# A change to a kernel

A Trainium2 kernel in Tile. Each change is traced through the code before it is run; then its result is given, and at the end why.

## The inputs

From the reference program:

~~~python
D_MODEL = 1024
BATCH = 1
SEQ = 256
DEPTH = 1
DEC_BATCH = 1
DEC_SEQ = 2048
PAST_LEN = 128
EPS = 1e-6
CHUNK = 64
GLA_HEADS = 4
GLA_DK = 32
GLA_DV = 64
GLA_RANK = 16
GLA_GATE_NORM = 16.0
GLA_QK = GLA_HEADS * GLA_DK
GLA_V = GLA_HEADS * GLA_DV
GLA_COLS = 2 * GLA_QK + 2 * GLA_V + 2 * GLA_RANK
RWKV_HEADS = 4
RWKV_HD = 64
RWKV_W = RWKV_HEADS * RWKV_HD
RWKV_W_RANK = 64
RWKV_A_RANK = 64
RWKV_G_RANK = 128
RWKV_LN_EPS = 64e-5
RWKV_COLS = 3 * RWKV_W + 2 * RWKV_W_RANK + 2 * RWKV_A_RANK + RWKV_G_RANK
SSD_HEADS = 8
SSD_HD = 64
SSD_INNER = SSD_HEADS * SSD_HD
SSD_STATE = 128
SSD_GROUPS = 2
SSD_CONV = 5
SSD_CONV_CH = SSD_INNER + 2 * SSD_GROUPS * SSD_STATE
SSD_COLS = SSD_INNER + SSD_CONV_CH + 2 * SSD_HEADS
D_MIX = GLA_V + RWKV_W + SSD_INNER
D_IN = GLA_COLS + RWKV_COLS + SSD_COLS
D_FF = -(-8 * D_MODEL // (3 * 256)) * 256
kernel_name = 'hybrid_gla_rwkv7_ssd_bidir_encoder'
~~~

## The kernel

This version passes the check below. Parts that the changes do not touch are left out, as marked.

~~~python
from contextlib import ExitStack
import numpy as np
import concourse.bass as bass
import concourse.tile as tile
# ... lines 5 to 11 stand in the diff
DRAM = bass.MemoryType.DRAM
P = 128
D = 1024
KD = D // P
DFF = 2816
FT = DFF // P
TB = 256
GS = 512
EPS = 1e-6
EM05 = float(np.exp(-0.5))
G_Q, G_K, G_V, G_G, G_A = 0, 128, 256, 512, 768
R0 = 800
S_Z, S_X, S_DT = 1952, 2464, 3488
def constants():
    a = np.arange(128)
    c = np.arange(64)
    ident = np.eye(128, dtype=np.float32)
    le = (a[:, None] <= a[None, :]).astype(np.float32)
    ge = (a[:, None] >= a[None, :]).astype(np.float32)
    gt = (a[:, None] > a[None, :]).astype(np.float32)
    lt = (a[:, None] < a[None, :]).astype(np.float32)
    blk = (a[:, None] // 64 == a[None, :] // 64).astype(np.float32)
    ones = np.ones((128, 128), np.float32)
    j, t = c[:, None], c[None, :]
# ... lines 36 to 49 stand in the diff
        off += x.shape[1]
    ci, iwhere, ioff = [], {}, 0
# ... lines 52 to 66 stand in the diff
class Encoder:
    def __init__(self, ctx, tc, ins, y_prompt, y_sample):
        self.ctx, self.tc, self.nc, self.ins = ctx, tc, tc.nc, ins
        self.Lp, self.Ls = ins["x_prompt"].shape[1], ins["x_sample"].shape[1]
        self.NT = self.Lp + self.Ls
        self.NB = self.NT // TB
        self.yp, self.ys = y_prompt, y_sample
        self.flip = 0
        pool = lambda n, b, **k: ctx.enter_context(tc.tile_pool(name=n, bufs=b, **k))
        self.cp = pool("const", 1)
        self.wp = pool("weights", 2)
        self.hp = pool("dense", 1)
        self.mp = pool("mix", 1)
        self.dps = pool("dps", 3, space=PSUM)
# ... lines 81 to 83 left out
        self.dr = pool("dram", 1, space=DRAM)
    def tt(self, out, a, b, op, eng=None):
        (eng or self.nc.vector).tensor_tensor(out=out, in0=a, in1=b, op=op)
    def ts(self, out, a, s1, s2=None, op0=ALU.mult, op1=ALU.add, eng=None):
        e = eng or self.nc.vector
        if s2 is None:
            e.tensor_scalar(out=out, in0=a, scalar1=s1, scalar2=None, op0=op0)
        else:
            e.tensor_scalar(out=out, in0=a, scalar1=s1, scalar2=s2, op0=op0, op1=op1)
    def stt(self, out, a, s, b, op0, op1, eng=None):
        (eng or self.nc.vector).scalar_tensor_tensor(out=out, in0=a, scalar=s, in1=b, op0=op0, op1=op1)
    def act(self, out, in_, f, **k):
        self.nc.scalar.activation(out=out, in_=in_, func=f, **k)
    def copy(self, out, in_, eng):
        if eng == "a":
            self.nc.scalar.activation(out=out, in_=in_, func=AF.Copy)
        elif eng == "p":
            self.nc.gpsimd.tensor_copy(out=out, in_=in_)
        else:
            self.nc.vector.tensor_copy(out=out, in_=in_)
# ... lines 104 to 112 stand in the diff
    def m(self, shape, tag, dt=F32, bufs=1):
        if tag in self.SLOT:
            tag, bufs = self.SLOT[tag], 1
        self.uid = getattr(self, "uid", 0) + 1
        return self.mp.tile(shape, dt, tag=tag, name=f"{tag}_{self.uid}", bufs=bufs)
    def ps(self, pool, tag):
        self.uid = getattr(self, "uid", 0) + 1
        return pool.tile([P, 512], F32, tag=tag, name=f"{tag}_{self.uid}")
    def bc(self, ap, axis, n):
        a = ap.unsqueeze(axis)
        s = list(a.shape)
        s[axis] = n
        return a.to_broadcast(s)
    def setup(self):
# ... lines 127 to 133 stand in the diff
        def col(name, ap, n, scale=None):
            t = cp.tile([P, n], F32, name=name)
            with nc.allow_non_contiguous_dma(reason="parameters by channel"):
                nc.gpsimd.dma_start(out=t[:], in_=ap)
            return t
        def row(name, ap, n):
            t = cp.tile([P, n], F32, name=name)
            nc.gpsimd.dma_start(out=t[:], in_=ap.partition_broadcast(P))
# ... lines 142 to 147 stand in the diff
        self.ts(self.hmu[:], self.mu[:], 0.5)
        w0 = col("w0", ins["rwkv_w0"][0].rearrange("d (t p) -> p (d t)", p=P), 4)
        a0 = col("a0", ins["rwkv_a0"][0].rearrange("d (t p) -> p (d t)", p=P), 4)
        self.hw0 = cp.tile([P, 4], F32, name="hw0")
        self.ts(self.hw0[:], w0[:], 0.5)
        self.ha0 = cp.tile([P, 4], F32, name="ha0")
        self.ts(self.ha0[:], a0[:], 0.5)
# ... lines 155 to 175 left out
        cw = cp.tile([P, 8, 5], F32, name="cw")
        with nc.allow_non_contiguous_dma(reason="parameters by channel"):
            for k in range(5):
                nc.gpsimd.dma_start(out=cw[:, :, k], in_=ins["ssd_conv_w"][0, k].rearrange("(t p) -> p t", p=P))
        self.cw = cp.tile([P, 8, 5], F32, name="cwh")
# ... lines 181 to 195 left out
        self.k1, self.keps = const(1.0, "k1"), const(EPS, "keps")
# ... lines 197 to 200 left out
        self.m128 = cp.tile([P, 2, 128], F32, name="m128")
        nc.vector.memset(self.m128[:], 1.0)
        nc.vector.memset(self.m128[:, :, 0:1], 0.0)
        dr = lambda s, n: self.dr.tile(s, F32, name=n, tag=n)
        self.d_rk = dr([P, 9, self.NT], "d_rk")
        self.d_xb = dr([P, 8, self.NT], "d_xb")
# ... lines 207 to 213 stand in the diff
        self.q_g = [dr([P, 902], f"q_g{b}") for b in range(self.NB)]
        self.q_s = [dr([P, 1296], f"q_s{c}") for c in range(2 * self.NB)]
    def seq(self, b):
        return (0, self.Lp) if b * TB < self.Lp else (self.Lp, self.NT)
    def xrow(self, t):
        if t < self.Lp:
            return self.ins["x_prompt"][0, t:t + P, :], self.yp[0, t:t + P, :]
        t -= self.Lp
        return self.ins["x_sample"][0, t:t + P, :], self.ys[0, t:t + P, :]
    def panel(self, srcs, kt):
        n = sum(w for _, w in srcs)
# ... lines 225 to 315 stand in the diff
        o = a0 - (b * TB - h)
        self.nc.sync.dma_start(out=t[:, :, o:o + a1 - a0], in_=dram[:, :n, a0:a1])
        if o:
            self.nc.gpsimd.memset(t[:, :, 0:o], 0.0)
        e = o + a1 - a0
        if e < TB + 2 * h:
            self.nc.gpsimd.memset(t[:, :, e:TB + 2 * h], 0.0)
    def rwkv_prep(self, b):
        nc = self.nc
        p = self.m([P, 9, 260], "b9")
        pv = p[:, :, 0:258]
# ... lines 327 to 338 left out
        for dst, up, src, bias in ((sw, self.wup, 6, self.hw0), (sa, self.aup, 7, self.ha0)):
# ... lines 340 to 345 left out
        gO = self.m([P, 3, 2, 256], "qo")
        ps = self.ps(self.sps, "s")
# ... lines 348 to 352 left out
        cs = self.m([P, 16, 64], "b4c")
# ... lines 354 to 359 left out
        kn, sq = self.m([P, 2, 256], "b2a"), self.m([P, 2, 256], "b2b")
# ... lines 361 to 363 left out
        ps = self.ps(self.sps, "s")
# ... lines 365 to 373 left out
        for d in range(2):
            self.tt(kd[:, 2 * d:2 * d + 2], kd[:, 2 * d:2 * d + 2], k, ALU.mult)
            self.stt(sa[:, 2 * d:2 * d + 2], sa[:, 2 * d:2 * d + 2], -1.0, kn[:], ALU.mult, ALU.mult)
        for t in range(2):
            self.stt(sq[:, t], r[:, t], self.rk[:, t:t + 1], k[:, t], ALU.mult, ALU.mult)
        ps = self.ps(self.sps, "s")
        for t in range(2):
# ... lines 381 to 391 stand in the diff
            else:
                ea, er, eb = en[:, :, 1:65], en[:, :, 0:64], ep[:, :, 0:64]
            self.tt(AR[:, :, 0], c4(kn[:]), ea, ALU.mult)
# ... lines 395 to 403 stand in the diff
        for c in range(4):
            for t in range(2):
                self.nc.tensor.transpose(ps[c // 2][0:64, (c % 2) * 256 + t * P:(c % 2) * 256 + (t + 1) * P],
                                         v[:, t, 64 * c:64 * c + 64], self.c["ident"])
# ... lines 408 to 422 stand in the diff
                for cc in range(2):
                    for t in range(2):
                        o = (2 * cc + t) * P
# ... lines 426 to 432 stand in the diff
            ps = self.ps(self.sps, "s")
            for c in range(4):
                for t in range(2):
                    o = (2 * c + t) * 64
# ... lines 437 to 448 stand in the diff
                for e in range(2):
                    h = slice(64 * e, 64 * e + 64)
# ... lines 451 to 465 stand in the diff
            wt = WT[:, :, c:c + 1].to_broadcast([P, 2, 64])
            if d == 1:
                S2 = self.m([P, 2, 64], "S", bufs=4)
                self.tt(S2[:], S, wt, ALU.mult)
                S = S2[:]
            Z = self.ps(self.cps, "c")[:, 0:128].rearrange("p (t n) -> p t n", t=2)
# ... lines 472 to 486 left out
            N = self.ps(self.cps, "c")[:, 0:128].rearrange("p (t n) -> p t n", t=2)
# ... lines 488 to 496 left out
            Sn = self.m([P, 2, 64], "S", bufs=4)
# ... lines 498 to 500 left out
            S = Sn[:]
        return Yv, S
    def gla_a(self, b, S):
        nc = self.nc
        p = self.m([P, 5, 256], "gp")
        t0 = b * TB
# ... lines 507 to 510 left out
        ps = self.ps(self.sps, "s")
        pv = ps[:].rearrange("p (d n) -> p d n", d=2)
# ... lines 513 to 521 left out
        cs = self.m([P, 4, 128], "g2c")
        for d in range(2):
            self.scan(cs[:, 2 * d:2 * d + 2], self.m128, la[:, d])
        qg = self.m([P, 902], "qg")
# ... lines 526 to 551 left out
        for c in range(2):
            cc = slice(c * P, (c + 1) * P)
            pf, pb = self.ps(self.sps, "s"), self.ps(self.sps, "s")
            qx = []
# ... lines 556 to 564 left out
                nc.tensor.transpose(tp[:, d * P:(d + 1) * P], kd[:, d, cc], self.c["ident"])
            kt = self.m([P, 2, 128], "gkt")
# ... lines 567 to 577 left out
            up = self.ps(self.sps, "s")
# ... lines 579 to 584 left out
            Sn = self.m([P, 64], "gS", bufs=3)
            self.stt(Sn[:], up[:, 0:64], lm[:, c:c + 1], Se[:], ALU.mult, ALU.add)
            S = Sn[:]
        nc.scalar.dma_start(out=self.q_g[b][:], in_=qg[:])
        return S
    def gla_b(self, b, S):
        nc = self.nc
        qg = self.m([P, 902], "qgb")
        nc.sync.dma_start(out=qg[:], in_=self.q_g[b][:])
        gt = self.m([P, 2, 256], "ggt")
        nc.sync.dma_start(out=gt[:], in_=self.d_gl[:, 2:4, b * TB:b * TB + TB])
        o = qg[:, 0:512].rearrange("p (t n) -> p t n", t=2)
        for c in (1, 0):
            cc = slice(c * P, (c + 1) * P)
            Sm = self.m([P, 64], "gSm", bufs=2)
# ... lines 600 to 606 stand in the diff
                self.mm(Ov[64 * e:64 * e + 64, t], Sm[:], qx[:, h])
            self.tt(o[:, :, cc], Ov, o[:, :, cc], ALU.add)
            Se = self.m([P, 64], "gSe", bufs=2)
            self.ts(Se[:], S, qg[:, 898 + c:899 + c], eng=nc.gpsimd)
# ... lines 611 to 617 stand in the diff
            self.mm(ps[:, t * 256:(t + 1) * 256], self.c["blk"], sq[:, t])
        fl = sq[:].rearrange("p t n -> p (t n)")
        self.act(fl, ps[:], AF.Ln, scale=1.0 / 64, bias=self.keps[:])
        self.act(fl, fl, AF.Exp, scale=-0.5)
        self.act(gt[:], gt[:], AF.Silu)
        self.stt(sq[:], sq[:], self.gnorm[:], o, ALU.mult, ALU.mult)
        self.tt(sq[:], sq[:], gt[:], ALU.mult)
        return sq[:], S
    def ssd_a(self, b, S):
# ... lines 627 to 634 left out
        xc = x[:, :, 0:256]
        self.act(xc, y, AF.Tanh)
        self.stt(xc.opt() if False else xc, xc, 1.0, y, ALU.add, ALU.mult)
        dr = self.m([48, 256], "sdr")
        nc.sync.dma_start(out=dr[32:48, :], in_=self.d_gl[32:48, 4, b * TB:b * TB + TB])
        ps = self.ps(self.sps, "s")
# ... lines 641 to 658 left out
        self.tt(da[:], dt[:], self.bc(self.A[:], 1, 2), ALU.mult)
        dd = self.m([P, 2, 8], "s6")
        self.tt(dd[:], dt[:, :, 0:8], dt[:, :, 8:16], ALU.subtract)
        for c in range(2):
            cc = slice(c * P, (c + 1) * P)
            S = self.ssd_chunk(b, c, cc, xc, dt, da, dd, S)
# ... lines 665 to 671 stand in the diff
        xs = self.m([P, 8, 64], "sxs")
        self.copy(xs[:].rearrange("p h n -> p (h n)"), ps[:], "a")
        ps = self.ps(self.sps, "s")
        for g in range(2):
            nc.tensor.transpose(ps[:, g * P:(g + 1) * P], xc[:, 4 + g, cc], self.c["ident"])
        Bt = self.m([P, 2, 128], "sBt")
        self.copy(Bt[:].rearrange("p g n -> p (g n)"), ps[:, 0:256], "a")
        ps = self.ps(self.sps, "s")
# ... lines 680 to 685 left out
        ex = self.m([P, 48], "sex")
# ... lines 687 to 695 left out
        for g in range(2):
            hs = slice(4 * g, 4 * g + 4)
            wp = self.ps(self.sps, "s")
# ... lines 699 to 712 left out
        yo = self.ps(self.sps, "s")
        for g in range(2):
            self.mm(yo[:, g * 256:(g + 1) * 256], xc[:, 6 + g, cc], S[:, 4 * g:4 * g + 4].rearrange("p h n -> p (h n)"))
        yv = qs[:, 0:512].rearrange("p (h n) -> p h n", h=8)
        self.tt(yv, yo[:].rearrange("p (h n) -> p h n", h=8), self.bc(ex[:, 0:8], 2, 64), ALU.mult)
        self.tt(qs[:, 0:512], yd[:], qs[:, 0:512], ALU.add)
        xd = self.m([P, 8, 64], "sxd")
# ... lines 720 to 727 stand in the diff
            self.tt(xu[:], xs[:], self.bc(cu[:, 8 * d:8 * d + 8], 2, 64), ALU.mult, nc.gpsimd if d else None)
            up = self.ps(self.sps, "s")
# ... lines 730 to 752 stand in the diff
        self.tt(tv, tv, qs[:, 0:512], ALU.add)
        self.tt(tv, tv, z[:], ALU.mult)
        ss = self.m([P, 1], "sss")
        self.act(z[:], tv, AF.Square, accum_out=ss[:])
# ... lines 757 to 768 stand in the diff
        return {"r": self.zeros([P, 2, 64], "S"), "g": self.zeros([P, 64], "gS"), "s": self.zeros([P, 8, 64], "sS")}
    def pass_a(self, b, st):
        q, UV, gO = self.rwkv_prep(b)
        loc = self.rwkv_local(q, 0)
        Y, st["r"] = self.rwkv_chain(0, q, UV, loc, st["r"])
        self.copy(gO[:, 0], Y, "a")
        self.nc.scalar.dma_start(out=self.q_o[b][:], in_=gO[:].rearrange("p a t n -> p (a t n)"))
        st["s"] = self.ssd_a(b, st["s"])
        st["g"] = self.gla_a(b, st["g"])
# ... lines 778 to 788 stand in the diff
        gO = self.m([P, 3, 2, 256], "qo")
        nc.sync.dma_start(out=gO[:].rearrange("p a t n -> p (a t n)"), in_=self.q_o[b][:])
        loc = self.rwkv_local(q, 1)
        Y, st["r"] = self.rwkv_chain(1, q, UV, loc, st["r"])
        y = gO[:, 0]
        self.tt(y, Y, y, ALU.add)
        ps = self.ps(self.sps, "s")
        for t in range(2):
            self.mm(ps[:, t * 256:(t + 1) * 256], self.c["blk"], y[:, t])
        p2 = lambda a: a.rearrange("p (t n) -> p t n", t=2)
        self.stt(y, p2(ps[:]), -1.0 / 64, y, ALU.mult, ALU.add)
        sq = self.m([P, 2, 256], "b2a")
        self.tt(sq[:], y, y, ALU.mult, nc.gpsimd)
        ps = self.ps(self.sps, "s")
        for t in range(2):
            self.mm(ps[:, t * 256:(t + 1) * 256], self.c["blk"], sq[:, t])
        fl = sq[:].rearrange("p t n -> p (t n)")
        self.act(fl, ps[:], AF.Ln, scale=1.0 / 64, bias=self.kgn[:])
        self.act(fl, fl, AF.Exp, scale=-0.5)
        self.tt(y, y, sq[:], ALU.mult)
        for t in range(2):
            self.stt(y[:, t], y[:, t], self.lng[:, t:t + 1], gO[:, 1, t], ALU.mult, ALU.add)
            self.stt(y[:, t], y[:, t], self.lnb[:, t:t + 1], gO[:, 2, t], ALU.add, ALU.mult)
        put(2, 2, y, oc)
        og, st["g"] = self.gla_b(b, st["g"])
        put(0, 2, og, oc)
        for c in (1, 0):
            tv, st["s"] = self.ssd_b(b, c, st["s"])
# ... lines 817 to 895 stand in the diff
                if need > end or (need == end and need != hi):
                    break
                if done * TB == lo:
# ... lines 899 to 910 stand in the diff
        "ssd_D", "ssd_norm", "norm_ffn", "ffn_gate", "ffn_up", "ffn_down", "final_norm"]
def build(inputs):
    from concourse import bacc
    nc = bacc.Bacc("TRN2", target_bir_lowering=False, num_devices=1)
    arrays, ins = {}, {}
    for name in _INS + ["cf", "ci"]:
        a = np.ascontiguousarray({"cf": CF, "ci": CI}[name] if name in ("cf", "ci") else inputs[name])
        arrays[f"in_{name}"] = a
        ins[name] = nc.dram_tensor(f"in_{name}", a.shape, mybir.dt.from_np(a.dtype), kind="ExternalInput").ap()
# ... lines 920 to 929 left out
~~~

## The check

Each version is built for the chip and then run in the instruction-level simulator with its race detector on. The run must end, and the outputs must be finite and agree with the reference within bounds. A version can fail by a data race, a semaphore race, a deadlock, NaN or inf, wrong values, a read of memory that it has not written, or a refusal by the build. The simulator fills memory that was never written with NaN and refuses most reads of bytes that still belong to an earlier tile. Tile gives a tile its slot at its first write; tiles of one tag take their slots in the order in which the code first writes them, while other ready work may be reordered; a deadlock over slots is found when the kernel is built.

## Change 1, to the kernel above

~~~diff
--- before.py
+++ after.py
@@ -5,7 +5,8 @@
 from concourse import mybir
 F32 = mybir.dt.float32
 F32R = mybir.dt.float32r
-I32 = mybir.dt.int32
+BF16 = mybir.dt.bfloat16
+I8 = mybir.dt.int8
 AF = mybir.ActivationFunctionType
 ALU = mybir.AluOpType
 PSUM = bass.MemoryType.PSUM
@@ -36,14 +37,12 @@
     no = np.zeros((64, 64), bool)
     mf = np.block([[no, j <= t], [j < t, j <= t]]).astype(np.float32)
     mb = np.block([[no, j >= t], [j > t, j > t]]).astype(np.float32)
-    mnf = np.tile(j < t, (2, 1)).astype(np.float32)
-    mnb = np.tile(j > t, (2, 1)).astype(np.float32)
     hm = (a[:, None] // 32 == np.arange(4)[None, :]).astype(np.float32)
     m2f = np.tile((j + 1 == t) & (t % 2 == 1), (2, 1)).astype(np.float32)
     m2b = np.tile((t + 1 == j) & (j % 2 == 1), (2, 1)).astype(np.float32)
     i64 = np.tile(np.eye(64, dtype=np.float32), (2, 1))
-    cf = [ident, le, ge, gt, lt, blk, ones, mf, mb, mnf, mnb, m2f, m2b, i64, hm]
-    names = ["ident", "le", "ge", "gt", "lt", "blk", "ones", "mf", "mb", "mnf", "mnb", "m2f", "m2b", "i64", "hm"]
+    cf = [ident, le, ge, gt, lt, blk, ones, mf, mb, m2f, m2b, i64, hm]
+    names = ["ident", "le", "ge", "gt", "lt", "blk", "ones", "mf", "mb", "m2f", "m2b", "i64", "hm"]
     where, off = {}, 0
     for n, x in zip(names, cf):
         where[n] = (off, x.shape[1])
@@ -52,15 +51,15 @@
     for b in (2, 4, 8, 16):
         low = (j // (2 * b) == t // (2 * b)) & ((j // b) % 2 == 1) & ((t // b) % 2 == 0)
         for n, x in ((f"t{b}f", low), (f"t{b}b", low.T)):
-            ci.append(np.tile(x, (2, 1)).astype(np.int32))
+            ci.append(np.tile(x, (2, 1)).astype(np.int8))
             iwhere[n] = (ioff, 64)
             ioff += 64
     low = (j >= 32) & (t < 32)
     for n, x in (("w32f", low.T), ("w32b", low)):
-        ci.append(np.tile(x, (2, 1)).astype(np.int32))
+        ci.append(np.tile(x, (2, 1)).astype(np.int8))
         iwhere[n] = (ioff, 64)
         ioff += 64
-    ci.append(gt.astype(np.int32))
+    ci.append(gt.astype(np.int8))
     iwhere["gt"] = (ioff, 128)
     return np.concatenate(cf, 1), where, np.concatenate(ci, 1), iwhere
 CF, CF_AT, CI, CI_AT = constants()
@@ -104,9 +103,10 @@
     def mm(self, out, lhsT, rhs, start=True, stop=True, tp=None):
         self.nc.tensor.matmul(out, lhsT=lhsT, rhs=rhs, start=start, stop=stop, tile_position=tp)
     SLOT = {"gp": "b9", "av0": "b9", "av1": "b9x", "acc0": "b4a", "acc1": "b4b", "acc2": "b4c", "acc3": "b4d", "gate": "b4e",
-            "sG": "b4a", "srh0": "b4b", "srh1": "b4c", "sE": "b4d", "sxu": "b4e",
+            "sG": "b4a", "srh0": "b4b", "srh1": "b4c", "sE": "b4d", "sxu": "b4e", "sxd": "b2b",
             "g2a": "b4a", "g2b": "b4b", "g2c": "b4c", "g2d": "b4d", "g2a2": "b4a", "g2b2": "b4b", "g2e": "b4e", "g2f": "b2a",
-            "gP": "b2b", "sxd": "b2b", "gqx0": "b9x", "gqx1": "pk", "pk0": "pk", "pk1": "pk", "qgb": "qg", "ggt": "gv", "qsb": "qs", "sz": "sxs", "mT": "gv"}
+            "gP": "b4c", "gqx0": "b9x", "gqx1": "b4d", "gqxb": "b2b", "gsq": "b2a",
+            "qgb": "qg", "ggt": "gv", "qsb": "qs", "sz": "sxs", "TX": "BK", "N": "b2a", "sBt": "gkt", "sC": "scb"}
     def scan(self, out, mask, x):
         self.nc.vector.tensor_tensor_scan(out=out.rearrange("p a b -> p (a b)"), data0=mask[:].rearrange("p a b -> p (a b)"),
                                           data1=x, initial=0.0, op0=ALU.mult, op1=ALU.add)
@@ -127,7 +127,7 @@
         nc, ins, cp = self.nc, self.ins, self.cp
         cf = cp.tile([P, CF.shape[1]], F32, name="cf")
         nc.sync.dma_start(out=cf[:], in_=ins["cf"])
-        ci = cp.tile([P, CI.shape[1]], I32, name="ci")
+        ci = cp.tile([P, CI.shape[1]], I8, name="ci")
         nc.scalar.dma_start(out=ci[:], in_=ins["ci"])
         self.c = {n: cf[:, o:o + w] for n, (o, w) in CF_AT.items()}
         self.ci = {n: ci[:, o:o + w] for n, (o, w) in CI_AT.items()}
@@ -142,6 +142,8 @@
             return t
         chan = lambda n: ins[n][0].rearrange("(t p) -> p t", p=P)
         self.mu = col("mu", chan("rwkv_mu"), 9)
+        self.gmix = col("gmix", chan("norm_mix"), KD)
+        self.gffn = col("gffn", chan("norm_ffn"), KD)
         self.omu = cp.tile([P, 9], F32, name="omu")
         self.ts(self.omu[:], self.mu[:], -1.0, 1.0)
         self.hmu = cp.tile([P, 9], F32, name="hmu")
@@ -207,7 +209,7 @@
         self.d_gl = dr([P, 5, self.NT], "d_gl")
         self.d_v = dr([self.NT, 256], "d_v")
         self.d_z = dr([self.NT, 512], "d_z")
-        self.d_mix = dr([P, KD, self.NT], "d_mix")
+        self.d_x2 = dr([self.NT, D], "d_x2")
         self.q_r = [dr([P, 2056], f"q_r{b}") for b in range(self.NB)]
         self.q_v = [dr([64, 1024], f"q_v{b}") for b in range(self.NB)]
         self.q_o = [dr([P, 1536], f"q_o{b}") for b in range(self.NB)]
@@ -225,91 +227,90 @@
         nc, out = self.nc, []
         for k0 in range(0, kt, 4):
             kn = min(4, kt - k0)
-            raw = self.wp.tile([P, 4, 256], F32, tag="wr", name="wr", bufs=2)
-            o = 0
-            for ap, w in srcs:
-                with nc.allow_non_contiguous_dma(reason="column panel"):
-                    nc.sync.dma_start(out=raw[:, :kn, o:o + w], in_=ap[k0 * P:(k0 + kn) * P, :].rearrange("(k p) n -> p k n", p=P))
-                o += w
             hi = self.wp.tile([P, 4, 256], F32R, tag="wh", name="wh", bufs=3)
             lo = self.wp.tile([P, 4, 256], F32R, tag="wl", name="wl", bufs=3)
-            self.copy(hi[:, :kn, :n], raw[:, :kn, :n], "a")
-            self.tt(lo[:, :kn, :n], raw[:, :kn, :n], hi[:, :kn, :n], ALU.subtract)
+            for j in range(0, kn, 2):
+                raw = self.wp.tile([P, 2, 256], F32, tag="wr", name="wr", bufs=3)
+                o = 0
+                for ap, w in srcs:
+                    with nc.allow_non_contiguous_dma(reason="column panel"):
+                        nc.sync.dma_start(out=raw[:, :, o:o + w], in_=ap[(k0 + j) * P:(k0 + j + 2) * P, :].rearrange("(k p) n -> p k n", p=P))
+                    o += w
+                self.copy(hi[:, j:j + 2, :n], raw[:, :, :n], "a")
+                self.tt(lo[:, j:j + 2, :n], raw[:, :, :n], hi[:, j:j + 2, :n], ALU.subtract)
             out += [(hi[:, k], lo[:, k]) for k in range(kn)]
         return out
-    def norm_T(self, x, g, hT, i):
-        junk = self.hp.tile([P, D], F32, tag="h", name="junk")
+    def inv_rms(self, x):
+        junk = self.hp.tile([P, D], BF16, tag="junk", name="junk")
         ss = self.hp.tile([P, 1], F32, tag="ss", name="ss", bufs=4)
         self.act(junk[:], x, AF.Square, accum_out=ss[:])
         rs = self.hp.tile([P, 1], F32, tag="rs", name="rs", bufs=4)
         self.act(rs[:], ss[:], AF.Ln, scale=1.0 / D, bias=self.keps[:])
         self.act(rs[:], rs[:], AF.Exp, scale=-0.5)
-        h = self.hp.tile([P, D], F32, tag="h", name="h")
-        self.stt(h[:], x, rs[:], g, ALU.mult, ALU.mult)
+        return rs[:]
+    def norm_T(self, src, g, hT, i):
+        h = self.hp.tile([P, D], F32, tag="x", name="x", bufs=2)
+        self.nc.sync.dma_start(out=h[:], in_=src)
+        self.ts(h[:], h[:], self.inv_rms(h[:]))
+        cols = slice(i * P, (i + 1) * P)
         for q in range(2):
             ps = self.ps(self.dps, "d")
             for k in range(4):
                 self.nc.tensor.transpose(ps[:, k * P:(k + 1) * P], h[:, (4 * q + k) * P:(4 * q + k + 1) * P], self.c["ident"])
-            v = ps[:].rearrange("p (k t) -> p k t", k=4)
-            hi = hT[0][:, 4 * q:4 * q + 4, i * P:(i + 1) * P]
-            self.copy(hi, v, "a")
-            self.tt(hT[1][:, 4 * q:4 * q + 4, i * P:(i + 1) * P], v, hi, ALU.subtract)
-    def gain(self, ap):
-        t = self.hp.tile([P, D], F32, tag="gain", name="gain")
-        self.nc.gpsimd.dma_start(out=t[:], in_=ap.partition_broadcast(P))
-        return t[:]
+            for k in range(4):
+                v, c = ps[:, k * P:(k + 1) * P], 4 * q + k
+                self.act(hT[0][:, c, cols], v, AF.Copy, scale=g[:, c:c + 1])
+                self.stt(hT[1][:, c, cols], v, g[:, c:c + 1], hT[0][:, c, cols], ALU.mult, ALU.subtract)
     def new_hT(self, n):
         return [self.hp.tile([P, KD, GS], F32R, tag=f"hT{i}", name=f"hT{i}") for i in range(2)]
-    def acc3(self, jobs, kt):
-        for ps, lhs, rhs in jobs:
-            for k in range(kt):
-                for a, b in ((0, 0), (0, 1), (1, 0)):
-                    self.mm(ps, lhs(k, a), rhs(k, b), start=k == 0 and a + b == 0, stop=k == kt - 1 and a == 1)
+    def acc3(self, ps, lhs, rhs, kt):
+        for k in range(kt):
+            for a, b in ((0, 0), (0, 1), (1, 0)):
+                self.mm(ps, lhs(k, a), rhs(k, b), start=k == 0 and a + b == 0, stop=k == kt - 1 and a == 1)
+    def evac(self, out, in_):
+        self.flip += 1
+        self.copy(out, in_, "a" if self.flip % 2 else "v")
     def in_chan(self, hT, t0, n, cols, dst):
         w = self.ins["w_in"][0]
         pan = self.panel([(w[:, o:o + c], c) for o, c in cols], KD)
-        jobs, c0 = [], 0
+        c0 = 0
         for dram, idx, rows in dst:
             ps = self.ps(self.dps, "d")
-            jobs.append((ps[:rows, :n], lambda k, a, c0=c0, rows=rows: pan[k][a][:, c0:c0 + rows], lambda k, a: hT[a][:, k, :n]))
+            self.acc3(ps[:rows, :n], lambda k, a: pan[k][a][:, c0:c0 + rows], lambda k, a: hT[a][:, k, :n], KD)
+            ev = self.hp.tile([P, GS], F32, tag="ev", name="ev", bufs=2)
+            self.evac(ev[:rows, :n], ps[:rows, :n])
+            self.nc.sync.dma_start(out=dram[:rows, idx, t0:t0 + n], in_=ev[:rows, :n])
             c0 += rows
-        self.acc3(jobs, KD)
-        for (dram, idx, rows), job in zip(dst, jobs):
+    def tok(self, lhs, pan, i, kt):
+        ps = self.ps(self.dps, "d")
+        self.acc3(ps[:, :256], lambda k, a: lhs[a][:, k, i * P:(i + 1) * P], lambda k, a: pan[k][a], kt)
+        return ps[:, :256]
+    def in_tok(self, hT, t0, n, off, dst, d0):
+        pan = self.panel([(self.ins["w_in"][0][:, off:off + 256], 256)], KD)
+        for i in range(n // P):
+            ps = self.tok(hT, pan, i, KD)
             ev = self.hp.tile([P, GS], F32, tag="ev", name="ev", bufs=2)
-            self.flip += 1
-            self.copy(ev[:rows, :n], job[0], "a" if self.flip % 2 else "v")
-            self.nc.sync.dma_start(out=dram[:rows, idx, t0:t0 + n], in_=ev[:rows, :n])
-    def tok_jobs(self, lhs, pan, nt):
-        banks = [self.ps(self.dps, "d") for _ in range((nt + 1) // 2)]
-        out = [banks[i // 2][:, 256 * (i % 2):256 * (i % 2) + 256] for i in range(nt)]
-        return out, [(out[i], lambda k, a, i=i: lhs[a][:, k, i * P:(i + 1) * P], lambda k, a: pan[k][a]) for i in range(nt)]
-    def in_tok(self, hT, t0, n, off, dst, d0):
-        w = self.ins["w_in"][0]
-        pan = self.panel([(w[:, off:off + 256], 256)], KD)
-        out, jobs = self.tok_jobs(hT, pan, n // P)
-        self.acc3(jobs, KD)
+            self.evac(ev[:, :256], ps)
+            self.nc.sync.dma_start(out=dst[t0 + i * P:t0 + (i + 1) * P, d0:d0 + 256], in_=ev[:, :256])
+    def normed(self, t0, n, gain, src):
+        hT = self.new_hT(n)
         for i in range(n // P):
-            ev = self.hp.tile([P, GS], F32, tag="ev", name="ev", bufs=2)
-            self.flip += 1
-            self.copy(ev[:, :256], out[i], "a" if self.flip % 2 else "v")
-            self.nc.sync.dma_start(out=dst[t0 + i * P:t0 + (i + 1) * P, d0:d0 + 256], in_=ev[:, :256])
-    def in_proj(self, t0, n):
-        hT = self.new_hT(n)
-        g = self.gain(self.ins["norm_mix"][0])
-        for i in range(n // P):
-            x = self.hp.tile([P, D], F32, tag="x", name="x", bufs=1)
-            self.nc.sync.dma_start(out=x[:], in_=self.xrow(t0 + i * P)[0])
-            self.norm_T(x[:], g, hT, i)
-        for i in range(4):
-            self.in_chan(hT, t0, n, [(R0 + 256 * i, 256)], [(self.d_rk, 2 * i, P), (self.d_rk, 2 * i + 1, P)])
-        self.in_chan(hT, t0, n, [(R0 + 1024, 128), (G_A, 32), (S_DT, 16)], [(self.d_rk, 8, P), (self.d_gl, 4, 48)])
-        for i in range(4):
-            self.in_chan(hT, t0, n, [(S_X + 256 * i, 256)], [(self.d_xb, 2 * i, P), (self.d_xb, 2 * i + 1, P)])
-        self.in_chan(hT, t0, n, [(G_Q, 256)], [(self.d_gl, 0, P), (self.d_gl, 1, P)])
-        self.in_tok(hT, t0, n, G_V, self.d_v, 0)
-        self.in_chan(hT, t0, n, [(G_G, 256)], [(self.d_gl, 2, P), (self.d_gl, 3, P)])
-        for i in range(2):
-            self.in_tok(hT, t0, n, S_Z + 256 * i, self.d_z, 256 * i)
+            self.norm_T(src(t0 + i * P), gain, hT, i)
+        return hT
+    def in_proj(self, t0, n, parts):
+        hT = self.normed(t0, n, self.gmix, lambda t: self.xrow(t)[0])
+        if 1 in parts:
+            for i in range(4):
+                self.in_chan(hT, t0, n, [(R0 + 256 * i, 256)], [(self.d_rk, 2 * i, P), (self.d_rk, 2 * i + 1, P)])
+            self.in_chan(hT, t0, n, [(R0 + 1024, 128), (G_A, 32), (S_DT, 16)], [(self.d_rk, 8, P), (self.d_gl, 4, 48)])
+            for i in range(4):
+                self.in_chan(hT, t0, n, [(S_X + 256 * i, 256)], [(self.d_xb, 2 * i, P), (self.d_xb, 2 * i + 1, P)])
+            self.in_chan(hT, t0, n, [(G_Q, 256)], [(self.d_gl, 0, P), (self.d_gl, 1, P)])
+            self.in_tok(hT, t0, n, G_V, self.d_v, 0)
+        if 2 in parts:
+            self.in_chan(hT, t0, n, [(G_G, 256)], [(self.d_gl, 2, P), (self.d_gl, 3, P)])
+            for i in range(2):
+                self.in_tok(hT, t0, n, S_Z + 256 * i, self.d_z, 256 * i)
     def load_halo(self, t, dram, n, b, h):
         lo, hi = self.seq(b)
         a0, a1 = max(lo, b * TB - h), min(hi, b * TB + TB + h)
@@ -381,11 +382,10 @@
             self.mm(ps[:, t * 256:(t + 1) * 256], self.c["blk"], sq[:, t])
         self.tt(gO[:, 1], ps[:].rearrange("p (t n) -> p t n", t=2), v, ALU.mult)
         c4 = lambda a: a.rearrange("p t (c n) -> p (t c) n", n=64)
-        pk = {}
-        for d in range(2):
-            q = self.m([P, 2056], f"pk{d}")
-            AR = q[:, 0:1024].rearrange("p (u s n) -> p u s n", u=8, s=2)
-            BK = q[:, 1024:2048].rearrange("p (u s n) -> p u s n", u=8, s=2)
+        for d in (1, 0):
+            q = self.m([P, 1032], "AR"), self.m([P, 1024], "BK")
+            AR = q[0][:, 0:1024].rearrange("p (u s n) -> p u s n", u=8, s=2)
+            BK = q[1][:].rearrange("p (u s n) -> p u s n", u=8, s=2)
             ep, en = EP[:, 8 * d:8 * d + 8], EN[:, 8 * d:8 * d + 8]
             if d == 0:
                 ea, er, eb = ep[:, :, 0:64], ep[:, :, 1:65], en[:, :, 1:65]
@@ -395,9 +395,10 @@
             self.tt(AR[:, :, 1], c4(r), er, ALU.mult)
             self.tt(BK[:, :, 0], c4(sa[:, 2 * d:2 * d + 2]), eb, ALU.mult)
             self.tt(BK[:, :, 1], c4(kd[:, 2 * d:2 * d + 2]), eb, ALU.mult)
-            self.copy(q[:, 2048:2056].unsqueeze(2), ep[:, :, 64:65], "p")
-            pk[d] = q
-        nc.scalar.dma_start(out=self.q_r[b][:], in_=pk[1][:])
+            self.copy(q[0][:, 1024:1032].unsqueeze(2), ep[:, :, 64:65], "p")
+            if d:
+                nc.scalar.dma_start(out=self.q_r[b][:, 0:1032], in_=q[0][:])
+                nc.scalar.dma_start(out=self.q_r[b][:, 1032:2056], in_=q[1][:])
         UV = self.m([P, 4, 4, 64], "UV")
         nc.gpsimd.memset(UV[0:64], 0.0)
         ps = [self.ps(self.sps, "s") for _ in range(2)]
@@ -408,15 +409,15 @@
         for i in range(2):
             self.copy(UV[64:128, 2 * i:2 * i + 2], ps[i][0:64, :].rearrange("p (c u n) -> p c u n", c=2, u=4), "va"[i])
         nc.scalar.dma_start(out=self.q_v[b][:], in_=UV[64:128].rearrange("p c u n -> p (c u n)"))
-        return pk[0], UV, gO
+        return q, UV, gO
     def rwkv_local(self, q, d):
         nc = self.nc
-        AR = q[:, 0:1024].rearrange("p (t c n) -> p t c n", t=2, c=4)
-        BK = q[:, 1024:2048].rearrange("p (t c n) -> p t c n", t=2, c=4)
+        AR = q[0][:, 0:1024].rearrange("p (t c n) -> p t c n", t=2, c=4)
+        BK = q[1][:].rearrange("p (t c n) -> p t c n", t=2, c=4)
         s = "fb"[d]
         SC = self.m([P, 4, 2, 2, 128], "SC")
         N = self.m([P, 4, 2, 64], "N")
-        msk, mn = self.c["m" + s], self.c["mn" + s]
+        msk, mn = self.c["m" + s], self.c["lt" if d == 0 else "gt"]
         for i in range(2):
             for e in range(2):
                 ps = self.ps(self.sps, "s")
@@ -426,7 +427,7 @@
                         self.mm(ps[:, o:o + P], BK[64 * e:64 * e + 64, t, 2 * i + cc], AR[64 * e:64 * e + 64, t, 2 * i + cc])
                 pv = ps[:].rearrange("p (c t n) -> p c t n", c=2, t=2)
                 self.tt(SC[:, 2 * i:2 * i + 2, :, e], pv, self.bc(self.bc(msk, 1, 2), 1, 2), ALU.mult)
-                self.tt(N[64 * e:64 * e + 64, 2 * i:2 * i + 2], pv[0:64, :, :, 0:64], self.bc(self.bc(mn[0:64], 1, 2), 1, 2), ALU.mult)
+                self.tt(N[64 * e:64 * e + 64, 2 * i:2 * i + 2], pv[0:64, :, :, 0:64], self.bc(self.bc(mn[0:64, 0:64], 1, 2), 1, 2), ALU.mult)
         SC = SC[:].rearrange("p c t e n -> p c (t e) n")
         BKt = self.m([P, 4, 2, 2, 64], "BKt")
         for e in range(2):
@@ -437,12 +438,13 @@
                     nc.tensor.transpose(ps[:, o:o + 64], BK[64 * e:64 * e + 64, t, c], self.c["ident"][64 * e:64 * e + 64, 64 * e:64 * e + 64])
             self.copy(BKt[:, :, :, e], ps[:].rearrange("p (c t n) -> p c t n", c=4, t=2), "av"[e])
         BKt = BKt[:].rearrange("p c t e n -> p c (t e) n")
-        W, T, X = self.m([P, 8, 64], "W"), self.m([P, 8, 64], "T"), self.m([P, 8, 64], "X")
+        W, TX = self.m([P, 8, 64], "W"), self.m([P, 2, 8, 64], "TX")
+        T, X = TX[:, 0], TX[:, 1]
         Nu = N[:].rearrange("p c t n -> p (c t) n")
         self.tt(W[:], Nu, self.bc(self.c["m2" + s], 1, 8), ALU.mult)
         self.tt(W[:], W[:], self.bc(self.c["i64"], 1, 8), ALU.add)
         fl = lambda a: a.rearrange("p u n -> p (u n)")
-        nc.vector.transpose(out=fl(T[:]), in_=fl(W[:]))
+        nc.vector.transpose(out=fl(T), in_=fl(W[:]))
         def prod(L, R):
             ps = self.ps(self.sps, "s")
             for u in range(8):
@@ -451,15 +453,15 @@
                     self.mm(ps[h, u * 64:(u + 1) * 64], L[h, u], R[h, u])
             return ps[:].rearrange("p (u n) -> p u n", u=8)
         for bl in (2, 4, 8, 16):
-            self.copy(X[:], prod(Nu, T), "a")
-            nc.vector.copy_predicated(out=T[:], mask=self.bc(self.ci[f"t{bl}{s}"], 1, 8), data=prod(W, X))
-            nc.vector.transpose(out=fl(W[:]), in_=fl(T[:]))
-        self.copy(X[:], prod(Nu, T), "a")
+            self.copy(X, prod(Nu, T), "a")
+            nc.vector.copy_predicated(out=T, mask=self.bc(self.ci[f"t{bl}{s}"], 1, 8), data=prod(W, X))
+            nc.vector.transpose(out=fl(W[:]), in_=fl(T))
+        self.copy(X, prod(Nu, T), "a")
         nc.vector.copy_predicated(out=W[:], mask=self.bc(self.ci["w32" + s], 1, 8), data=prod(X, W))
         return AR, SC, BKt, W[:].rearrange("p (c t) n -> p c t n", c=4)
     def rwkv_chain(self, d, q, UV, loc, S):
         AR, SC, BKt, W = loc
-        WT = q[:, 2048:2056].rearrange("p (t c) -> p t c", t=2)
+        WT = q[0][:, 1024:1032].rearrange("p (t c) -> p t c", t=2)
         Y = self.ps(self.yps, "y")
         Yv = Y[:].rearrange("p (t n) -> p t n", t=2)
         for c in (range(4) if d == 0 else range(3, -1, -1)):
@@ -600,7 +602,7 @@
             self.ts(Sm[:], S, qg[:, 900 + c:901 + c])
             O = self.ps(self.sps, "s")
             Ov = O[:, 0:256].rearrange("p (t n) -> p t n", t=2)
-            qx = self.m([P, 4, 128], "gqx0")
+            qx = self.m([P, 4, 128], "gqxb")
             self.tt(qx[:], self.bc(qg[:, 512 + c * P:512 + (c + 1) * P], 1, 4), self.bc(self.c["hm"], 2, 128), ALU.mult, nc.gpsimd)
             for h in range(4):
                 t, e = h // 2, h % 2
@@ -611,7 +613,7 @@
             Sn = self.m([P, 64], "gS", bufs=3)
             self.stt(Sn[:], qg[:, 768 + 64 * c:832 + 64 * c], qg[:, 896 + c:897 + c], Se[:], ALU.mult, ALU.add)
             S = Sn[:]
-        sq = self.m([P, 2, 256], "g2a")
+        sq = self.m([P, 2, 256], "gsq")
         self.tt(sq[:], o, o, ALU.mult, nc.gpsimd)
         ps = self.ps(self.sps, "s")
         for t in range(2):
@@ -665,7 +667,7 @@
         return S
     def ssd_chunk(self, b, c, cc, xc, dt, da, dd, S):
         nc = self.nc
-        qs = self.m([P, 1296], "qs")
+        qs = self.m([P, 1040], "qs")
         ps = self.ps(self.sps, "s")
         for i in range(4):
             nc.tensor.transpose(ps[:, i * P:(i + 1) * P], xc[:, i, cc], self.c["ident"])
@@ -720,8 +722,8 @@
         self.tt(xd[:], xs[:], self.bc(self.sD[:], 2, 64), ALU.mult, nc.gpsimd)
         self.tt(yv, yv, xd[:], ALU.add, nc.gpsimd)
         self.copy(qs[:, 512:520], ex[:, 8:16], "p")
-        self.copy(qs[:, 520:776].rearrange("p (g n) -> p g n", g=2), xc[:, 6:8, cc], "p")
-        self.copy(qs[:, 1288:1296], ex[:, 40:48], "p")
+        nc.scalar.dma_start(out=self.q_s[2 * b + c][:, 1040:1296].rearrange("p (g n) -> p g n", g=2), in_=xc[:, 6:8, cc])
+        self.copy(qs[:, 1032:1040], ex[:, 40:48], "p")
         Sn = None
         for d in range(2):
             xu = self.m([P, 8, 64], "sxu", bufs=2)
@@ -730,23 +732,25 @@
             for g in range(2):
                 self.mm(up[:, g * 256:(g + 1) * 256], Bt[:, g], xu[:, 4 * g:4 * g + 4].rearrange("p h n -> p (h n)"))
             if d == 0:
-                Sn = self.m([P, 8, 64], "sS", bufs=3)
+                Sn = self.m([P, 8, 64], "sS", bufs=2)
                 self.tt(Sn[:], S, self.bc(ex[:, 32:40], 2, 64), ALU.mult, nc.gpsimd)
                 self.tt(Sn[:], up[:].rearrange("p (h n) -> p h n", h=8), Sn[:], ALU.add)
             else:
-                self.copy(qs[:, 776:1288], up[:], "a")
-        nc.scalar.dma_start(out=self.q_s[2 * b + c][:], in_=qs[:])
+                self.copy(qs[:, 520:1032], up[:], "a")
+        nc.scalar.dma_start(out=self.q_s[2 * b + c][:, 0:1040], in_=qs[:])
         return Sn[:]
     def ssd_b(self, b, c, S):
         nc = self.nc
-        qs = self.m([P, 1296], "qsb")
-        nc.sync.dma_start(out=qs[:], in_=self.q_s[2 * b + c][:])
+        qs = self.m([P, 1040], "qsb")
+        nc.sync.dma_start(out=qs[:], in_=self.q_s[2 * b + c][:, 0:1040])
+        C = self.m([P, 256], "sC")
+        nc.sync.dma_start(out=C[:], in_=self.q_s[2 * b + c][:, 1040:1296])
         z = self.m([P, 512], "sz")
         nc.sync.dma_start(out=z[:], in_=self.d_z[b * TB + c * P:b * TB + (c + 1) * P, :])
         self.act(z[:], z[:], AF.Silu)
         yo = self.ps(self.sps, "s")
         for g in range(2):
-            self.mm(yo[:, g * 256:(g + 1) * 256], qs[:, 520 + g * P:520 + (g + 1) * P], S[:, 4 * g:4 * g + 4].rearrange("p h n -> p (h n)"))
+            self.mm(yo[:, g * 256:(g + 1) * 256], C[:, g * P:(g + 1) * P], S[:, 4 * g:4 * g + 4].rearrange("p h n -> p (h n)"))
         t = self.m([P, 8, 64], "sxd")
         self.tt(t[:], yo[:].rearrange("p (h n) -> p h n", h=8), self.bc(qs[:, 512:520], 2, 64), ALU.mult)
         tv = t[:].rearrange("p h n -> p (h n)")
@@ -757,12 +761,12 @@
         self.act(ss[:], ss[:], AF.Ln, scale=1.0 / 512, bias=self.keps[:])
         self.act(ss[:], ss[:], AF.Exp, scale=-0.5)
         self.stt(tv, tv, ss[:], self.snorm[:], ALU.mult, ALU.mult)
-        Sn = self.m([P, 8, 64], "sS", bufs=3)
-        self.tt(Sn[:], S, self.bc(qs[:, 1288:1296], 2, 64), ALU.mult, nc.gpsimd)
-        self.tt(Sn[:], Sn[:], qs[:, 776:1288].rearrange("p (h n) -> p h n", h=8), ALU.add, nc.gpsimd)
+        Sn = self.m([P, 8, 64], "sS", bufs=2)
+        self.tt(Sn[:], S, self.bc(qs[:, 1032:1040], 2, 64), ALU.mult, nc.gpsimd)
+        self.tt(Sn[:], Sn[:], qs[:, 520:1032].rearrange("p (h n) -> p h n", h=8), ALU.add, nc.gpsimd)
         return tv, Sn[:]
     def zeros(self, shape, tag):
-        t = self.m(shape, tag, bufs={"S": 4, "gS": 3, "sS": 3}[tag])
+        t = self.m(shape, tag, bufs={"S": 4, "gS": 3, "sS": 2}[tag])
         self.nc.vector.memset(t[:], 0.0)
         return t[:]
     def states(self):
@@ -778,11 +782,14 @@
     def pass_b(self, b, st):
         nc = self.nc
         t0 = b * TB
+        mix = [self.m([P, KD, TB], f"mix{i}", F32R) for i in range(2)]
         def put(k0, kn, src, cols):
-            nc.scalar.dma_start(out=self.d_mix[:, k0:k0 + kn, cols], in_=src)
-        oc = slice(t0, t0 + TB)
-        q = self.m([P, 2056], "pk1")
-        nc.sync.dma_start(out=q[:], in_=self.q_r[b][:])
+            self.copy(mix[0][:, k0:k0 + kn, cols], src, "a")
+            self.tt(mix[1][:, k0:k0 + kn, cols], src, mix[0][:, k0:k0 + kn, cols], ALU.subtract)
+        oc = slice(0, TB)
+        q = self.m([P, 1032], "AR"), self.m([P, 1024], "BK")
+        nc.sync.dma_start(out=q[0][:], in_=self.q_r[b][:, 0:1032])
+        nc.sync.dma_start(out=q[1][:], in_=self.q_r[b][:, 1032:2056])
         UV = self.m([P, 4, 4, 64], "UV")
         nc.gpsimd.memset(UV[0:64], 0.0)
         nc.sync.dma_start(out=UV[64:128].rearrange("p c u n -> p (c u n)"), in_=self.q_v[b][:])
@@ -817,79 +824,57 @@
             ps = self.ps(self.sps, "s")
             for i in range(4):
                 nc.tensor.transpose(ps[:, i * P:(i + 1) * P], tv[:, i * P:(i + 1) * P], self.c["ident"])
-            mT = self.m([P, 4, P], "mT")
-            self.copy(mT[:], ps[:].rearrange("p (k n) -> p k n", k=4), "a")
-            put(4, 4, mT[:], slice(t0 + c * P, t0 + (c + 1) * P))
+            put(4, 4, ps[:].rearrange("p (k n) -> p k n", k=4), slice(c * P, (c + 1) * P))
+        for c in range(4):
+            cs = slice(256 * c, 256 * c + 256)
+            pan = self.panel([(self.ins["w_out"][0][:, cs], 256)], KD)
+            for i in range(2):
+                x = self.hp.tile([P, 256], F32, tag="xo", name="xo", bufs=1)
+                nc.sync.dma_start(out=x[:], in_=self.xrow(t0 + i * P)[0][:, cs])
+                self.tt(x[:], self.tok(mix, pan, i, KD), x[:], ALU.add)
+                nc.scalar.dma_start(out=self.d_x2[t0 + i * P:t0 + (i + 1) * P, cs], in_=x[:])
     def ffn(self, t0, n):
         nc, ins = self.nc, self.ins
         nt = n // P
-        acc = []
-        mix = self.new_hT(n)
+        hT = self.normed(t0, n, self.gffn, lambda t: self.d_x2[t:t + P, :])
+        acc = [self.m([P, D], f"acc{i}") for i in range(nt)]
         for i in range(nt):
-            raw = self.wp.tile([P, KD, P], F32, tag="wr", name="wr", bufs=2)
-            nc.sync.dma_start(out=raw[:], in_=self.d_mix[:, :, t0 + i * P:t0 + (i + 1) * P])
-            self.copy(mix[0][:, :, i * P:(i + 1) * P], raw[:], "a")
-            self.tt(mix[1][:, :, i * P:(i + 1) * P], raw[:], mix[0][:, :, i * P:(i + 1) * P], ALU.subtract)
-        for i in range(nt):
-            a = self.m([P, D], f"acc{i}")
-            nc.sync.dma_start(out=a[:], in_=self.xrow(t0 + i * P)[0])
-            acc.append(a)
-        for c in range(4):
-            cs = slice(256 * c, 256 * c + 256)
-            pan = self.panel([(ins["w_out"][0][:, cs], 256)], KD)
-            out, jobs = self.tok_jobs(mix, pan, nt)
-            self.acc3(jobs, KD)
-            for i in range(nt):
-                self.tt(acc[i][:, cs], out[i], acc[i][:, cs], ALU.add)
-        hT = self.new_hT(n)
-        g = self.gain(ins["norm_ffn"][0])
-        for i in range(nt):
-            self.norm_T(acc[i][:], g, hT, i)
-        for f0 in range(0, FT, 4):
-            fn = min(4, FT - f0)
+            nc.sync.dma_start(out=acc[i][:], in_=self.d_x2[t0 + i * P:t0 + (i + 1) * P, :])
+        f0 = 0
+        for fn in [2] + [4] * ((FT - 2) // 4):
             av = [self.m([P, 4, GS], f"av{i}", F32R) for i in range(2)]
             for f in range(0, fn, 2):
                 cs = slice((f0 + f) * P, (f0 + f + 2) * P)
-                pg = self.panel([(ins["ffn_gate"][0][:, cs], 256)], KD)
                 gate = self.m([P, 2, GS], "gate")
-                rhs = lambda k, a: hT[a][:, k, :n]
-                half = lambda p: [(self.ps(self.dps, "d")[:, :n], lambda k, a, j=j: p[k][a][:, j * P:(j + 1) * P], rhs) for j in range(2)]
-                jobs = half(pg)
-                self.acc3(jobs, KD)
-                for j in range(2):
-                    self.act(gate[:, j, :n], jobs[j][0], AF.Silu)
-                pu = self.panel([(ins["ffn_up"][0][:, cs], 256)], KD)
-                jobs = half(pu)
-                self.acc3(jobs, KD)
-                for j in range(2):
-                    self.tt(gate[:, j, :n], jobs[j][0], gate[:, j, :n], ALU.mult)
-                    self.copy(av[0][:, f + j, :n], gate[:, j, :n], "a")
-                    self.tt(av[1][:, f + j, :n], gate[:, j, :n], av[0][:, f + j, :n], ALU.subtract, nc.gpsimd)
+                for name in ("ffn_gate", "ffn_up"):
+                    pan = self.panel([(ins[name][0][:, cs], 256)], KD)
+                    for j in range(2):
+                        ps = self.ps(self.dps, "d")
+                        self.acc3(ps[:, :n], lambda k, a: pan[k][a][:, j * P:(j + 1) * P], lambda k, a: hT[a][:, k, :n], KD)
+                        if name == "ffn_gate":
+                            self.act(gate[:, j, :n], ps[:, :n], AF.Silu)
+                        else:
+                            self.tt(gate[:, j, :n], ps[:, :n], gate[:, j, :n], ALU.mult)
+                            self.copy(av[0][:, f + j, :n], gate[:, j, :n], "a")
+                            self.tt(av[1][:, f + j, :n], gate[:, j, :n], av[0][:, f + j, :n], ALU.subtract, nc.gpsimd)
             for c in range(4):
                 cs = slice(256 * c, 256 * c + 256)
                 pan = self.panel([(ins["ffn_down"][0][f0 * P:(f0 + fn) * P, cs], 256)], fn)
-                out, jobs = self.tok_jobs(av, pan, nt)
-                self.acc3(jobs, fn)
                 for i in range(nt):
-                    self.tt(acc[i][:, cs], out[i], acc[i][:, cs], ALU.add)
-        g = self.gain(ins["final_norm"])
+                    self.tt(acc[i][:, cs], self.tok(av, pan, i, fn), acc[i][:, cs], ALU.add)
+            f0 += fn
+        g = self.hp.tile([P, D], F32, tag="x", name="x", bufs=2)
+        nc.gpsimd.dma_start(out=g[:], in_=ins["final_norm"].partition_broadcast(P))
         for i in range(nt):
-            junk = self.hp.tile([P, D], F32, tag="h", name="junk")
-            ss = self.hp.tile([P, 1], F32, tag="ss", name="ss", bufs=4)
-            self.act(junk[:], acc[i][:], AF.Square, accum_out=ss[:])
-            self.act(ss[:], ss[:], AF.Ln, scale=1.0 / D, bias=self.keps[:])
-            self.act(ss[:], ss[:], AF.Exp, scale=-0.5)
-            h = self.hp.tile([P, D], F32, tag="h", name="h")
-            self.stt(h[:], acc[i][:], ss[:], g, ALU.mult, ALU.mult)
-            nc.scalar.dma_start(out=self.xrow(t0 + i * P)[1], in_=h[:])
+            self.stt(acc[i][:], acc[i][:], self.inv_rms(acc[i][:]), g[:], ALU.mult, ALU.mult)
+            nc.scalar.dma_start(out=self.xrow(t0 + i * P)[1], in_=acc[i][:])
     def run(self):
         self.setup()
-        groups = [(t0, min(GS, self.NT - t0)) for t0 in range(0, self.NT, GS)]
-        done = 0
-        st = None
-        for gi, (t0, n) in enumerate(groups):
-            self.in_proj(t0, n)
-            end = t0 + n
+        prompt = [(t, min(GS, self.Lp - t)) for t in range(0, self.Lp, GS)]
+        sample = [(t, min(GS, self.NT - t)) for t in range(self.Lp, self.NT, GS)]
+        done, st, sb = 0, None, None
+        def first(end):
+            nonlocal done, st
             while done < self.NB:
                 lo, hi = self.seq(done)
                 need = (done + 1) * TB
@@ -899,12 +884,31 @@
                     st = self.states()
                 self.pass_a(done, st)
                 done += 1
-        for t0, n in reversed(groups):
+        def second(t0, n):
+            nonlocal sb
             for b in range((t0 + n) // TB - 1, t0 // TB - 1, -1):
                 if (b + 1) * TB == self.seq(b)[1]:
-                    st = self.states()
-                self.pass_b(b, st)
-            self.ffn(t0, n)
+                    sb = self.states()
+                self.pass_b(b, sb)
+        for t0, n in prompt:
+            self.in_proj(t0, n, (1, 2))
+            first(t0 + n)
+        for k, (t0, n) in enumerate(sample):
+            self.in_proj(t0, n, (1,))
+            first(t0 + n)
+            if k == 0:
+                for g in reversed(prompt):
+                    second(*g)
+        for t0, n in reversed(sample):
+            self.in_proj(t0, n, (2,))
+        order = sample[::-1]
+        second(*order[0])
+        for g in prompt:
+            self.ffn(*g)
+        for k, g in enumerate(order):
+            if k + 1 < len(order):
+                second(*order[k + 1])
+            self.ffn(*g)
 _INS = ["x_prompt", "x_sample", "norm_mix", "w_in", "w_out", "gla_a_up", "gla_a_bias", "gla_norm",
         "rwkv_mu", "rwkv_w0", "rwkv_w_up", "rwkv_a0", "rwkv_a_up", "rwkv_g_up", "rwkv_k_k", "rwkv_k_a",
         "rwkv_r_k", "rwkv_ln_g", "rwkv_ln_b", "ssd_conv_w", "ssd_conv_b", "ssd_dt_bias", "ssd_A_log",
~~~

### Trace

1. The diff in order.
- Constants and `ci`: `mnf`/`mnb` dropped; masks int32 to int8.
- `SLOT`: `pk*` and `mT` go; `gP` to b4c, `gqx1` to b4d, `gqxb` to b2b, `gsq` to b2a, `TX` to BK, `N` to b2a, `sBt` to gkt, `sC` to scb.
- `setup`: `gmix`, `gffn` columns; `d_mix` becomes `d_x2`.
- `panel`: `raw` halved, tag "wr", three slots. `norm_T`/`inv_rms`: gain applied by channel, bf16 junk.
- `acc3`, `tok`, `in_chan`, `in_tok`, `in_proj(parts)` rewritten.
- `rwkv_prep`/`rwkv_local`: `q` is a pair AR [P,1032], BK [P,1024]; T and X share `TX`.
- `gla_b`: two new tags. `ssd_chunk`/`ssd_b`: `qs` is 1040 wide, C goes through DRAM; "sS" goes from bufs=3 to 2.
- `pass_b`: mix tiles and w_out; `ffn`: reads `d_x2`.
- `run`: new order, two states `st` and `sb`.

2. Constants. `mn` is now `self.c["lt" if d == 0 else "gt"]`, cut `[0:64, 0:64]`. `lt` is a[:,None] < a[None,:], equal to `j < t` in that corner; `gt` equals `j > t`. Both names stay in `names`, so this closes. The `copy_predicated` masks become int8 in both `CI` and the tile, so `ins["ci"]` and `ci` agree in dtype. The Trainium skill does not say which mask dtypes are allowed here, so a small doubt remains.

3. `panel`. Loop `for j in range(0, kn, 2)`: kn is 4 and 4 for KD=8. In `ffn`, fn is 2 then 4 five times: 2+20=22=FT. Every kn is even and all rows of hi and lo are written. A panel holds two of three slots of "wh" and "wl"; the third lets the next panel begin. Closed by `bufs=3`.

4. Lambdas capture `pan`, `c0`, `j` without defaults. Each is consumed by `acc3` in the same iteration, before rebinding. In `in_chan`, `c0 += rows` stands after `acc3`. Correct.

5. `norm_T`: h at tag "x" with two slots; transposes read the scaled h. `hT[0]` = v*g rounded to F32R, `hT[1]` = v*g minus that. ScalarE and VectorE read PSUM fp32, which the Trainium skill's PSUM page allows. `gmix` is [P, 8], column c for channels c*128 to c*128+127, which matches `(t p) -> p t`. The sum of squares goes to an F32 `ss`; only the junk is bf16.

6. `rwkv_prep` loops d = 1 then 0. Does d=0 overwrite AR before the DMA of d=1? The new tile takes the slot only after the release, which depends on the two DMAs reading the old one. The last trip leaves d=0 in `q`, as `return q` needs. `1024:1032` is written by the copy before the DMA of `0:1032`.

7. `TX` over BK. BK's last reads are the score matmuls and the `BKt` transposes, all written before the first write of TX. `rwkv_chain` uses `q[0]` only for WT and takes no BK in its printed lines. `N` over b2a: `kn` is last read in the `AR[:, :, 0]` products, and in `pass_b` the `sq` at b2a comes after the chain, when N is dead. Both close.

8. `gP` at b4c shares with `g2c`, and `gqx1` at b4d with `g2d`. The chunk lines of `gla_a` that would show the last use are left out; nothing is concluded. `gqxb` at b2b and `gsq` at b2a in `gla_b`: each qx is consumed by the matmuls of its chunk, and the pass_b `sq` is dead by `put(2, 2, y, oc)`.

9. `qs`: 0:512 y, 512:520 ex, 520:1032 up, 1032:1040 ex, so all 1040 columns are written before the DMA. C goes to columns 1040:1296 of `q_s`, 256 wide, read back into `sC`. Closed.

10. `in_proj` parts. Part 1 fills d_rk, d_xb, d_gl planes 0, 1, 4 and d_v. Part 2 fills d_gl planes 2, 3 and d_z, read by `gla_b` (`2:4`) and `ssd_b`. For sample, part 2 comes before `second(*order[0])`; prompt does both at once. `d_x2` is written by `pass_b` before each `ffn`. No unwritten read in these.

11. `run` with numbers. SEQ=256 and DEC_SEQ=2048 give Lp=256, Ls=2048, NB=9, taking the prompt as SEQ and the sample as DEC_SEQ; `setup_inputs` itself is not printed. prompt = [(0,256)]; sample = (256,512), (768,512), (1280,512), (1792,512).
`first(256)`: done=0, need=256 equals end and hi, so `pass_a(0)`. Sample k=0: `first(768)`: done=1, need=512, 1*256 equals lo, so `st = self.states()` and `pass_a(1)`. done=2: need=768 equals end but hi=2304, so break. At this point `st["s"]` is the Sn of block 1, chunk 1, and `pass_a(2)` must read it.
Then `k == 0` runs `second(0, 256)`: b=0, `sb = self.states()`, `pass_b(0, sb)`.

12. Do the tags have room for two live states? Count per tag at the point of a new write inside `pass_b(0)`.
- "S", 4 slots: `st["r"]` one, then S, S2 and Sn in turn; old S is released once S2 is formed. At most three or four: fits.
- "gS", 3 slots: `st["g"]`, current S, new Sn. Exactly three: fits.
- "sS", 2 slots: `st["s"]`, the zeros of `sb["s"]`, and Sn of `ssd_b`. Three are needed.

13. The third "sS" tile followed. `ssd_b(0, 1, S)` has `Sn = self.m([P, 8, 64], "sS", bufs=2)` and `self.tt(Sn[:], S, self.bc(qs[:, 1032:1040], 2, 64), ALU.mult, nc.gpsimd)`. This is Sn's first write, and it reads S, so the zeros tile cannot be released before it. The other slot is `st["s"]` of block 1. Could that be released earlier by moving `pass_a(2)` forward? Its last readers are the `yo` matmul of `ssd_chunk` and `self.tt(Sn[:], S, self.bc(ex[:, 32:40], 2, 64), ...)`; the latter first-writes a further "sS" tile. Tiles of one tag are first written in code order, so that write stands behind the Sn of `ssd_b`. Thus Sn of `ssd_b` waits for `pass_a(2)`, and `pass_a(2)` waits for Sn of `ssd_b`. "sS" is not in `SLOT`, so no other slot exists. The cycle holds on every schedule.

14. The old order never had two live states: all of `first` was finished before the reversed groups. The old three slots would also have held the three tiles counted in step 12, so the cut to 2 together with the interleaving makes the fault.

15. Remaining: `mix0` and `mix1` add 8 KiB per partition each, `pk0/pk1` and several dense buffers leave; the total cannot be formed from the printed lines. `put` reads PSUM by ScalarE and VectorE, legal. In `ffn`, `acc` is allocated after `normed`, and g takes one of two "x" slots. These close.

16. Weighing. The "sS" cycle is certain if the sample has more than one group, which 2048 rows give. The build should find it as a slot deadlock. Lesser doubts are the int8 mask, the space total and the unseen `gla_a` sharing. The forecast is a deadlock at build.

Verdict before the run: it deadlocks (chance of passing: 5 in 100).

### Result

The version deadlocked.

~~~text
DeadlockException: Deadlock detected!
Tile xo_4785 (needed by I-4786, InstDMACopy from kernel.py::833) is waiting for a slot of tag 'xo' (without tag= or offset=, a tile's tag is its name) of pool 'dense' (bufs=1); all of that tag's slots are held by xo_4756.
Tile x_5120 (needed by I-5121, InstDMACopy from kernel.py::253) is waiting for a slot of tag 'x' (without tag= or offset=, a tile's tag is its name) of pool 'dense' (bufs=2); all of that tag's slots are held by x_5050, x_5085.
Tile qs_489_4707 (needed by I-4708, InstDMACopy from kernel.py::745) is waiting for a slot of tag 'qs' of pool 'mix' (bufs=1); all of that tag's slots are held by qs_481_4678.
Tile sS_487_4697 (needed by I-4698, InstTensorTensor from kernel.py::85) is waiting for a slot of tag 'sS' of pool 'mix' (bufs=2); all of that tag's slots are held by sS_368_4077, sS_411_4221.
Tile UV_727_7087 (needed by I-7088, InstMemset from kernel.py::403) is waiting for a slot of tag 'UV' of pool 'mix' (bufs=1); all of that tag's slots are held by UV_558_6194.
Tile wh_4892 (needed by I-4896, InstActivation from kernel.py::98) is waiting for a slot of tag 'wh' (without tag= or offset=, a tile's tag is its name) of pool 'weights' (bufs=3); all of that tag's slots are held by wh_4746, wh_4814, wh_4824.
Tile d_500_4865 (needed by I-4866, InstMatmult from kernel.py::104) is waiting for a slot of tag 'd' of pool 'dps' (bufs=3); all of that tag's slots are held by d_497_4758, d_498_4787, d_499_4836.
Tile wr_4908 (needed by I-4909, InstDMACopy from kernel.py::237) is waiting for a slot of tag 'wr' (without tag= or offset=, a tile's tag is its name) of pool 'weights' (bufs=3); all of that tag's slots are held by wr_4894, wr_4898, wr_4904.
If the tiles on a line above must be live at the same time, raise bufs= for their tag or give some of them another tag.
  line 931, in kernel: nc, arrays = build(inputs)
  line 926, in build: with tile.TileContext(nc) as tc, ExitStack() as ctx:
~~~

## Trying a fix

Steps 12 and 13 found it: sS_487_4697, `ssd_b`'s Sn, waits while sS_368_4077 (`st`) and sS_411_4221 (`sb` zeros) hold both slots. Disjoint lifetimes are one repair; running `second` before the sample's `first` gives them without space.

~~~diff
--- before.py
+++ after.py
@@ -896,8 +896,8 @@
         for k, (t0, n) in enumerate(sample):
             self.in_proj(t0, n, (1,))
-            first(t0 + n)
             if k == 0:
                 for g in reversed(prompt):
                     second(*g)
+            first(t0 + n)
         for t0, n in reversed(sample):
             self.in_proj(t0, n, (2,))
~~~

The prompt's final `st` has no reader when `second` begins, and `sb` is dead before the sample's `states()`. Thus "sS" never needs more than an old and a new state, two slots. The dependencies through DRAM still follow program order, and no tile is added. The later `ffn` order and the int8 masks were not reached by a simulated run, so a hidden fault remains possible, but the printed lifetimes fit. Chance of passing: 80 in 100.

The patched version passed the check.

The run confirms that two "sS" slots are enough once the prompt's `second` stands before the sample's `first`; the patched version was not run on a chip. The patch cures the fault, since the two carried states no longer overlap. It gives up writing the first sample group's `pass_a` ahead of the prompt's `pass_b`. A third slot of "sS" costs 2 KiB per partition and was not run.

## Why change 1 failed

The deciding rule comes from the check's text: tiles of one tag are first written in code order. A carried state whose last reader also writes a later tile of that tag therefore cannot be freed by moving that reader forward. Before the change, "sS" had three slots and `run` finished every `pass_a` before any `pass_b`, so the two recurrences never held states at once.

On a chip. The build stops while the instructions are being ordered, so no program exists and nothing reaches a chip.

The trace in hindsight. The forecast of a deadlock at build was right. Step 13 decided it, with the counts of steps 11 and 12.

Step 3 errs twice. "All rows of hi and lo are written" is wrong for fn=2: rows 0 and 1 of four are written, and `out` takes only those. "A panel holds two of three slots" is true for KD=8; an `ffn_down` panel (fn 2 or 4) holds one.

Step 7's remark that `rwkv_chain` uses `q[0]` only for WT overlooks `AR`, a view of `q[0]` that the chain unpacks from `loc`. `q[0]` is a tile apart from BK, so the step's conclusion stands.

Step 12 counts "gS" one too high: in `gla_b` the current S is read only into Sm and Se, and Sn's first write reads Se, so S can be released before it and two slots are enough at that point. The conclusion that it fits stands.

Step 8 left `gP` and `gqx1` open because the `gla_a` lines are left out. Step 11 took Lp=256 and Ls=2048 as an assumption. Step 14's claim that three slots would carry the new order was not run.

The patched version keeps the int8 masks, the tag sharing and the space plan, so those doubts close for the check. No second fault showed.

To carry over. When a change interleaves two recurrences that share a tile tag, or cuts that tag's `bufs`, count the states that are still to be read when the next tile of the tag is first written, plus that tile, and check whether a carried state's last reader writes, or has to wait for, a later tile of that tag.
